# A change to a kernel

A Trainium2 kernel in Tile. Each change is traced through the code before it is run; then its result is given, and at the end why.

## The inputs

From the reference program:

~~~python
D_MODEL = 1024
BATCH = 1
SEQ = 512
DEPTH = 2
N_BRANCH = 4
MIX_W = D_MODEL // N_BRANCH
HEAD_DIM = 64
CONV_A_K = 31
NA_HEADS = MIX_W // HEAD_DIM
NA_ROWS = 8
NA_COLS = 16
GRID_W = 64
DIL_HEADS = MIX_W // HEAD_DIM
DIL_PAIRS = ((128, 1), (512, 4), (2048, 16))
SWA_Q_HEADS = MIX_W // HEAD_DIM
SWA_KV_HEADS = SWA_Q_HEADS // 2
SWA_WINDOW = 128
Q_BLOCK = 128
ROPE_THETA = 500000.0
ROPE_DIMS = HEAD_DIM // 4
D_FF = 2816
FFN_CONV_K = 3
EPS = 1e-6
NEG_INF = -1e30
IN_SIZES = (
    N_BRANCH * D_MODEL,
    2 * MIX_W,
    3 * NA_HEADS * HEAD_DIM,
    3 * DIL_HEADS * HEAD_DIM,
    SWA_Q_HEADS * HEAD_DIM,
    2 * SWA_KV_HEADS * HEAD_DIM,
)
N_IN = sum(IN_SIZES)
IN_SPLITS = [int(s) for s in np.cumsum(IN_SIZES)[:-1]]
kernel_name = 'hybrid_gated_parallel_encoder'
_drawn_inputs = setup_inputs
def setup_inputs(seed: int = 0) -> dict:
    key = jax.random.key(seed)
    ks = jax.random.split(key, 24)
    f32 = jnp.float32
    def nrm(k, shape, scale):
        return jax.random.normal(k, shape, f32) * scale
    def gain(k, shape):
        return 1.0 + 0.02 * jax.random.normal(k, shape, f32)
    return {
        'x': nrm(ks[0], (BATCH, SEQ, D_MODEL), 1.0),
        'g_mix': gain(ks[1], (DEPTH, D_MODEL)),
        'w_in': nrm(ks[2], (DEPTH, D_MODEL, N_IN), D_MODEL ** -0.5),
        'gate_b': nrm(ks[3], (DEPTH, N_BRANCH, D_MODEL), 0.01),
        'a_conv_w': nrm(ks[4], (DEPTH, CONV_A_K, MIX_W), CONV_A_K ** -0.5),
        'a_conv_b': nrm(ks[5], (DEPTH, MIX_W), 0.01),
        'a_ln_g': gain(ks[6], (DEPTH, MIX_W)),
        'a_ln_b': nrm(ks[7], (DEPTH, MIX_W), 0.01),
        'na_qn': gain(ks[8], (DEPTH, HEAD_DIM)),
        'na_kn': gain(ks[9], (DEPTH, HEAD_DIM)),
        'na_rpb': nrm(ks[10], (DEPTH, NA_HEADS, 2 * NA_ROWS - 1, 2 * NA_COLS - 1), 0.1),
        'dil_qn': gain(ks[11], (DEPTH, HEAD_DIM)),
        'dil_kn': gain(ks[12], (DEPTH, HEAD_DIM)),
        'swa_qn': gain(ks[13], (DEPTH, HEAD_DIM)),
        'swa_kn': gain(ks[14], (DEPTH, HEAD_DIM)),
        'swa_sink': nrm(ks[15], (DEPTH, SWA_Q_HEADS), 1.0),
        'w_branch': nrm(ks[16], (DEPTH, N_BRANCH, MIX_W, D_MODEL), MIX_W ** -0.5),
        'w_out': nrm(ks[17], (DEPTH, D_MODEL, D_MODEL), D_MODEL ** -0.5),
        'g_ffn': gain(ks[18], (DEPTH, D_MODEL)),
        'w_up': nrm(ks[19], (DEPTH, D_MODEL, 2 * D_FF), D_MODEL ** -0.5),
        'ffn_conv_w': nrm(ks[20], (DEPTH, FFN_CONV_K, 2 * D_FF), FFN_CONV_K ** -0.5),
        'ffn_conv_b': nrm(ks[21], (DEPTH, 2 * D_FF), 0.01),
        'w_down': nrm(ks[22], (DEPTH, D_FF, D_MODEL), D_FF ** -0.5),
    }
def setup_inputs(seed=0):
    import zlib
    import numpy as np
    out = dict(_drawn_inputs(seed))
    spreads = {}
    factors = {'g_mix': 4.214,
     'gate_b': 8.0,
     'a_conv_b': 5.786,
     'a_ln_g': 4.534,
     'a_ln_b': 8.0,
     'na_qn': 8.0,
     'na_kn': 8.0,
     'na_rpb': 5.194,
     'dil_qn': 8.0,
     'dil_kn': 8.0,
     'swa_qn': 8.0,
     'swa_kn': 8.0,
     'swa_sink': 8.0,
     'g_ffn': 2.801,
     'ffn_conv_b': 5.59}
    for name, (base, spread) in spreads.items():
        noise = np.random.default_rng([zlib.crc32(name.encode()), seed]).standard_normal(out[name].shape)
        drawn = base * np.exp(spread * noise) if base else spread * noise
        out[name] = __import__('jax').numpy.asarray(drawn.astype(out[name].dtype))
    for name, factor in factors.items():
        out[name] = (out[name] * factor).astype(out[name].dtype)
    return out
~~~

## The kernel

This version passes the check below. Parts that the changes do not touch are left out, as marked.

~~~python
from contextlib import ExitStack
from itertools import chain
import numpy as np
import concourse.bass as bass
from concourse import mybir
F32 = mybir.dt.float32
F32R = mybir.dt.float32r
I32 = mybir.dt.int32
AF = mybir.ActivationFunctionType
ALU = mybir.AluOpType
AX = mybir.AxisListType
PSUM = bass.MemoryType.PSUM
P = 128
L = 2
D = 1024
S = 512
KT = D // P
NB = S // P
DFF = 2816
NF = DFF // P
NP2 = 8
NK = NF - 2 * NP2
EPS = 1e-6
BIG = 1e30
EB = 4
LAG = 3
FIRST = 4000
_PAR = {}
_npar = 0
# ... lines 30 to 33 left out
NPAR = _npar
C_ID, C_ONE, C_COS, C_SIN, C_DIL, C_SWA = 0, 128, 136, 200, 264, 1160
NCST = 1544
NRES = C_DIL
WARM = 18
PHASE = 24
ORDER = (1, 2, 3, 0)
COL_A, COL_NA, COL_DIL, COL_SWA = 4096, 4608, 5376, 6144
def weight_units():
# ... lines 43 to 55 left out
    for d in range(8):
        units.append(('out', d, 1024))
    for i in range(NF):
        units.append(('up', i * P, 1024))
        units.append(('up', DFF + i * P, 1024))
    units.extend(('rows', (k0, h), 1024) for h in range(2) for k0 in range(0, NK, 2))
    units.extend(('quad', NK + 2 * j, 2048) for j in range(NP2))
    return units
UNITS = weight_units()
WLEN = sum(u[2] for u in UNITS) * P
def pack_weights(w_in, w_branch, w_out, w_up, w_down):
    out = np.empty((L, WLEN), np.float32)
    for l in range(L):
        off = 0
        for kind, a, n in UNITS:
# ... lines 71 to 87 left out
            dst.reshape(src.shape)[...] = src
    return out
def pack_params(i):
    out = np.empty((L, P, NPAR), np.float32)
    def put(l, name, arr):
        out[l, :, _PAR[name]:_PAR[name] + arr.shape[1]] = arr
    for l in range(L):
# ... lines 95 to 104 left out
        for name in ('na_qn', 'na_kn', 'dil_qn', 'dil_kn', 'swa_qn', 'swa_kn'):
            g = i[name][l]
            if not name.startswith('na'):
                rope.append(g[:16])
                g = np.concatenate([np.ones(16, np.float32), g[16:]])
# ... lines 110 to 112 left out
        put(l, 'sink', np.broadcast_to(i['swa_sink'][l], (P, 4)))
    return out
def na_tables(rpb):
    c_of = np.arange(S) // 8
    r_of = np.arange(S) % 8
    parts = []
    pad = np.concatenate([rpb.reshape(L, 4, -1), np.full((L, 4, 1), -BIG, np.float32)], -1)
    for blk, k0, k1 in ((1, 64, 320), (0, 0, 256), (3, 256, 512)):
        q = blk * P + np.arange(P)
        k = np.arange(k0, k1)
        cq, rq, ck, rk = c_of[q][:, None], r_of[q][:, None], c_of[k][None], r_of[k][None]
        cs = np.clip(cq - 8, 0, 48)
        ok = (ck >= cs) & (ck < cs + 16)
        idx = np.where(ok, (rk - rq + 7) * 31 + np.where(ok, ck - cq + 15, 0), 15 * 31)
        parts.append(pad[:, :, idx])
    return np.ascontiguousarray(np.concatenate(parts, -1), np.float32)
def constants():
    c = np.zeros((P, NCST), np.float32)
    c[:, C_ID:C_ID + P] = np.eye(P)
    c[:, C_ONE:C_ONE + 8] = 1.0
    p = np.arange(P)[:, None]
    d = np.arange(896)[None] - p - 384
    cnt = (np.abs(d) <= 64).astype(int) + ((d % 4 == 0) & (np.abs(d) <= 256)) + (d % 16 == 0)
    c[:, C_DIL:C_DIL + 896] = np.where(cnt > 0, np.log(np.maximum(cnt, 1)), -BIG)
    d = np.arange(384)[None] - P - p
    c[:, C_SWA:C_SWA + 384] = np.where(np.abs(d) <= 128, 0.0, -BIG)
    inv = np.power(500000.0, -(np.arange(0, 16, 2) / 16.0)).astype(np.float32)
    ang = (np.arange(S, dtype=np.float32)[:, None] * inv[None]).astype(np.float32).astype(np.float64)
    cos, sin = np.cos(ang), np.sin(ang)
    c[:, C_COS:C_COS + 64] = np.concatenate([cos, cos], 1).reshape(NB, P, 16).transpose(1, 0, 2).reshape(P, 64)
    c[:, C_SIN:C_SIN + 64] = np.concatenate([sin, -sin], 1).reshape(NB, P, 16).transpose(1, 0, 2).reshape(P, 64)
    return c
class Trunk:
    LOOK = 2
    def __init__(self, nc, tc, X0, xT, W, PAR, TB, CST, out):
        self.nc, self.tc = nc, tc
        self.X0, self.xT, self.W, self.PAR, self.TB, self.CST, self.out = X0, xT, W, PAR, TB, CST, out
    def weights(self, upto, ahead=3000, parts=1, queue=None):
        nc = self.nc
        while self.w_emitted < min(upto, len(self.w_list)):
            n, pieces = self.w_list[self.w_emitted]
            with self.tc.high_priority(offset=ahead):
                if n == 0:
                    n = 1024
                    raw = self.fp.tile([P, 1024], F32, name="w_raw", tag="w_more", bufs=2)
                else:
                    raw = self.wpool.tile([P, 1024], F32, name="w_raw", tag="w_raw", bufs=2)
                hi = self.wpool.tile([P, 1024], F32R, name="w_hi", tag="w_hi", bufs=3)
                lo = self.wpool.tile([P, 1024], F32R, name="w_lo", tag="w_lo", bufs=3)
# ... lines 162 to 176 left out
    def unit(self):
        self.weights(self.w_used + self.LOOK)
        self.w_used += 1
        return self.w_ready.pop(0)
    def mm(self):
        return self.psum.tile([P, 512], F32, name="mm", tag="mm", bufs=4)
    def aux(self):
        return self.psum.tile([P, 512], F32, name="aux", tag="aux", bufs=4)
    def prod(self, ps, wh, wl, xh, xl, start, stop):
        mm = self.nc.tensor.matmul
        mm(ps, lhsT=wh, rhs=xh, start=start, stop=False)
        mm(ps, lhsT=wh, rhs=xl, start=False, stop=False)
        self.last_mm = mm(ps, lhsT=wl, rhs=xh, start=False, stop=stop)
    def after_mm(self, ins):
        info = mybir.DependencyInfo(mybir.DependencyClass.NoSync, mybir.DependencyReason.SCHED_ONLY)
        self.tc.add_manual_dep(ins.ins, self.last_mm.ins.name, info, reason="pace")
    def first(self):
        return self.tc.high_priority(offset=FIRST)
    def block(self, ps):
        hi, lo = self.unit()
        for k in range(KT):
            s = slice(k * P, (k + 1) * P)
            self.prod(ps, hi[:, s], lo[:, s], self.Xh[k], self.Xl[k], k == 0, k == KT - 1)
            if k == KT // 2 - 1:
                self.tick()
    def rsqrt(self, pool, x, shape, y):
        v = self.nc.vector
        ii = pool.tile(shape, I32, name="rs_i", tag="rs_i", bufs=2)
        q = pool.tile(shape, F32, name="rs_q", tag="rs_q", bufs=2)
        v.tensor_single_scalar(ii, x.bitcast(I32), 1, ALU.logical_shift_right)
        v.tensor_scalar(y.bitcast(I32), ii, -1.0, float(0x5f3759df), ALU.mult, ALU.add)
        for _ in range(3):
            v.scalar_tensor_tensor(q, y, -0.5, y, ALU.mult, ALU.mult)
            v.tensor_tensor(q, q, x, ALU.mult)
            v.scalar_tensor_tensor(y, q, 1.5, y, ALU.add, ALU.mult)
    def par(self, name, i, rows=slice(None)):
        c = _PAR[name] + i
        return self.prm[rows, c:c + 1]
    def start_norm(self, g):
        self.gains = lambda d: self.par(g, d)
        self.sqacc = self.norm.tile([P, S + PHASE], F32, name="sqacc", tag="RB", bufs=1)[:, :S]
        self.Xh, self.Xl = [], []
    def norm_tile(self, d, xn, pool, lead=False):
        nc = self.nc
        g = self.gains(d)
        xh = self.xpool.tile([P, S], F32R, name=f"xh{d}", tag=f"xh{d}", bufs=1)
        xl = self.xpool.tile([P, S], F32R, name=f"xl{d}", tag=f"xl{d}", bufs=1)
# ... lines 224 to 234 left out
        else:
            sq = pool.tile([P, S], F32, name="sq", tag=self.sq_tag, bufs=2)
            nc.scalar.activation(sq, xn, AF.Square)
            nc.vector.tensor_tensor(self.sqacc, self.sqacc, sq, ALU.add)
    def finish_norm(self, delay, later=0, mid=0):
        nc = self.nc
        sqacc = self.sqacc
        self.rstd = self.norm.tile([P, NB], F32, name="rstd", tag="rstd", bufs=2)
        rstd = self.rstd
        def work():
# ... lines 245 to 250 left out
            with self.first():
                v = self.norm.tile([P, NB], F32, name="ms", tag="ms", bufs=2)
                nc.vector.tensor_scalar(v, ps[:, 0:NB], 1.0 / D, EPS, ALU.mult, ALU.add)
                self.rsqrt(self.norm, v, [P, NB], rstd)
            row = self.dram.tile([S], F32, name="row", tag="row", bufs=2)
# ... lines 256 to 262 left out
            self.RB = self.norm.tile([P, S + PHASE], F32, name="RB", tag="RB", bufs=1)[:, :S]
# ... lines 264 to 267 left out
    def glu(self):
        nc = self.nc
        for j in range(2):
            u = self.gp.tile([P, 542], F32, name="cv", tag="cv", bufs=4)
# ... lines 272 to 275 left out
            t = self.gp.tile([P, S], F32, name="t1", tag="t1", bufs=2)
            nc.vector.tensor_tensor(t, ps, self.RB, ALU.mult)
            th = self.gp.tile([P, S], F32, name="th", tag="th", bufs=3)
# ... lines 279 to 282 left out
            a = self.gp.tile([P, S], F32, name="t1", tag="t1", bufs=2)
# ... lines 284 to 287 left out
    def conv(self):
# ... lines 289 to 291 left out
        for j in range(2):
            u = self.glu_u[j]
            acc = self.gp.tile([P, 542], F32, name="cv", tag="cv", bufs=4)[:, :S]
# ... lines 295 to 302 left out
        mv = self.norm.tile([P, NB, 2], F32, name="mv", tag="mv", bufs=1)
        st = self.norm.tile([P, NB, 6], F32, name="bst", tag="bst", bufs=1)
# ... lines 305 to 316 left out
        ve = self.norm.tile([P, NB], F32, name="ms", tag="ms", bufs=2)
        v.tensor_scalar(ve, mv[:, :, 1], 1.0, EPS, ALU.mult, ALU.add)
        r = self.norm.tile([P, NB], F32, name="rln", tag="rln", bufs=1)
# ... lines 320 to 322 left out
        for h in range(2):
            un = self.gp.tile([P, 542], F32, name="cv", tag="cv", bufs=4)
# ... lines 325 to 332 left out
        for j in range(2):
# ... lines 334 to 338 left out
            z = self.gp.tile([P, 542], F32, name="cv", tag="cv", bufs=4)
            nc.scalar.activation(z[:, :S], ps, AF.Identity, scale=self.par('ln_g', j), bias=self.par('ln_b', j))
            th = self.gp.tile([P, S], F32, name="th", tag="th", bufs=3)
# ... lines 342 to 347 left out
    def y_tiles(self):
        return [self.gp.tile([P, 2, S], F32R, name=n, tag=n, bufs=2) for n in ("yh", "yl")]
    def token_major(self, evac, banks=None):
        pss = [(banks or self.mm)() for _ in range(NB)]
        mm = self.nc.tensor.matmul
        def prods(b, k):
            t, s = slice(b * P, (b + 1) * P), slice((k % 2) * S, (k % 2 + 1) * S)
            mm(pss[b], lhsT=self.Xh[k][:, t], rhs=hi[:, s], start=k == 0, stop=False)
            mm(pss[b], lhsT=self.Xh[k][:, t], rhs=lo[:, s], start=False, stop=False)
            self.last_mm = mm(pss[b], lhsT=self.Xl[k][:, t], rhs=hi[:, s], start=False, stop=k == KT - 1)
# ... lines 358 to 363 left out
        hi, lo = self.unit()
# ... lines 365 to 373 left out
    def qk_stats(self, Q, nq, nk, rope):
        nc = self.nc
        v = nc.vector
        H = nq + nk
        ss = self.ap.tile([P, NB, 8], F32, name="ss", tag="ss", bufs=2)
        Qv = [q[:, :H * 64].rearrange("p (h e) -> p h e", e=64) for q in Q]
        g = nc.gpsimd
        for b in range(NB):
            tag, bufs = ("e", EB) if rope is None else ("sqq", 2)
            sq = self.ap.tile([P, S], F32, name="sqq", tag=tag, bufs=bufs)
            nc.scalar.activation(sq[:, :H * 64], Q[b][:, :H * 64], AF.Square)
            v.tensor_reduce(ss[:, b, :H], sq[:, :H * 64].rearrange("p (h e) -> p h e", e=64), AX.X, ALU.add)
            if rope is not None:
                A = self.ap.tile([P, 8, 16], F32, name="rA", tag="rA", bufs=1)
                B = self.ap.tile([P, 8, 16], F32, name="rB", tag="rB", bufs=1)
# ... lines 389 to 404 left out
    def qk_norm(self, Q, nq, nk, gcol):
        nc = self.nc
        v = nc.vector
        QS, KH, KL = (self.ap.tile([P, 4, S], F32R, name=n, tag=n, bufs=1) for n in ("QS", "KH", "KL"))
# ... lines 409 to 412 left out
        def pair(j):
            ps = self.aux()
            for b in range(NB):
                nc.tensor.transpose(out=ps[:, b * P:(b + 1) * P], in_=Q[b][:, j * P:(j + 1) * P],
                                    identity=self.ident)
            return ps
        def split(ps, rows, g, hi, lo):
            src = nat(ps[rows])
            nc.scalar.activation(ord_(hi), src, AF.Copy, scale=g)
            v.scalar_tensor_tensor(ord_(lo), src, g, ord_(hi.bitcast(F32)), ALU.mult, ALU.subtract)
# ... lines 423 to 428 left out
        for n, todo in enumerate(steps):
# ... lines 430 to 442 left out
    def rsqrt8(self, ss, H):
        x = ss[:, :, :H]
        v = self.nc.vector
        y = self.ap.tile([P, NB, 8], F32, name="r8_y", tag="r8_y", bufs=2)
        q = self.ap.tile([P, NB, 8], F32, name="r8_q", tag="r8_q", bufs=1)
# ... lines 448 to 456 left out
    def new_Q(self):
        return [self.ap.tile([P, S], F32, name="Q", tag="Q", bufs=4) for _ in range(NB)]
    def new_V(self):
        return self.ap.tile([P, NB, 4, P], F32R, name="V", tag="V", bufs=2)
    def evac_v(self, V, b, ps, nh):
        nc = self.nc
        s = self.rstd[:, b:b + 1]
        src = ps.rearrange("p (h e) -> p h e", e=64)
        nc.scalar.activation(V[:, :nh, 0:64], src, AF.Copy, scale=s)
        nc.vector.scalar_tensor_tensor(V[:, :nh, 64:128], src, s, V[:, :nh, 0:64].bitcast(F32), ALU.mult,
                                       ALU.subtract)
    def evac_q(self, Q, n=S):
        def evac(b, ps):
            self.nc.scalar.activation(Q[b][:, :n], ps[:, :n], AF.Copy, scale=self.rstd[:, b:b + 1])
        return evac
    def project_qk(self):
        Q = self.new_Q()
        self.token_major(self.evac_q(Q))
        return Q
    def project_v(self, Vn, Vd):
        vn = self.ap.tile([P, 2, 2, 4, P], F32R, name="pt", tag="pt", bufs=2)
        turn = self.dram.tile([S // 8, 8, 4 * P], F32, name="turn", tag="turn", bufs=1)
        def evac(b, ps):
            t = vn[:, b // 2, b % 2]
            self.evac_v(t, b, ps[:, :256], 4)
            for e in range(2):
                self.nc.sync.dma_start(turn[:, 2 * b + e],
                                       t[64 * e:64 * e + 64].bitcast(F32).rearrange("p h x -> p (h x)"))
            self.evac_v(Vd[:, b], b, ps[:, 256:], 4)
        self.token_major(evac)
        self.Vs = [self.gp.tile([P, S], F32, name="mx", tag="mx", bufs=8).bitcast(F32R) for _ in range(3)]
# ... lines 488 to 492 left out
    def na_biases(self, l, wait):
        for _ in range(wait):
            yield
        mx = lambda: self.gp.tile([P, S], F32, name="mx", tag="mx", bufs=8)
        ends = [mx() for _ in range(4)]
        mids = [mx(), self.bias_tile()]
        for h in range(4):
            m = mids[h // 2][:, h % 2 * 256:(h % 2 + 1) * 256]
            self.nc.sync.dma_start(m, self.TB[l, h][:, 0:256])
            self.nc.sync.dma_start(ends[h], self.TB[l, h][:, 256:768])
            self.tabs[h] = (m, ends[h])
    def bias_tile(self, c=None, n=896):
        t = self.ap.tile([P, 896], F32, name="tab", tag="tab", bufs=1)
        if c is not None:
            self.nc.sync.dma_start(t[:, :n], self.CST[:, c:c + n])
        return t
    def project_swa(self, V):
        Q = self.new_Q()
        copy = self.evac_q(Q, 384)
        def evac(b, ps):
            copy(b, ps)
            self.evac_v(V[:, b], b, ps[:, 384:512], 2)
        self.token_major(evac)
        return Q
    def beside(self, g):
        done = []
        def work():
            yield from g
            done.append(True)
        def wait():
            while not done:
                yield
        self.side.append(work())
        return wait()
    def attention(self, kind, V, yi):
        nc = self.nc
        v = nc.vector
        QS, KH, KL = self.qk
        V = [V[:, b].rearrange("p h x -> p (h x)") for b in range(NB)]
# ... lines 532 to 538 left out
        def scores(h, i):
# ... lines 540 to 553 left out
            e = self.ap.tile([P, S], F32, name="e", tag="e", bufs=EB)
            mx = self.ap.tile([P, 1], F32, name="mx", tag="rl", bufs=4)
            nm = self.ap.tile([P, 1], F32, name="nm", tag="nm", bufs=4)
# ... lines 557 to 561 left out
            ls = self.ap.tile([P, 1], F32, name="ls", tag="ls", bufs=4)
            nc.scalar.activation(e[:, :n], e[:, :n], AF.Exp, bias=nm, accum_out=ls)
            if kind == 'swa':
                sk = self.ap.tile([P, 1], F32, name="sk", tag="sk", bufs=4)
                nc.scalar.activation(sk, self.par('sink', h), AF.Exp, bias=nm)
                nc.scalar.activation(ls, sk, AF.Identity, bias=ls)
            rl = self.ap.tile([P, 1], F32, name="rl", tag="rl", bufs=4)
# ... lines 569 to 571 left out
        def transposes(h, i, e):
            hf = i not in pairs[0]
            u = pairs[hf].index(i)
            if u == 0:
                pts[h, hf] = self.ap.tile([P, 2, 4, 256], F32R, name="pt", tag="pt", bufs=2)
# ... lines 577 to 590 left out
        def values(h, hf):
# ... lines 592 to 597 left out
            for n, (kb, qs) in enumerate(kbs):
# ... lines 599 to 601 left out
                if kind != 'dil':
                    nc.tensor.matmul(po.rearrange("p (t q) -> p t q", t=2)[:, :, qs], lhsT=vs, rhs=pt[:, :, kb, qs],
                                     start=n == 0, stop=last)
                    continue
                nc.tensor.matmul(po[:, qs], lhsT=vs, rhs=pt[:, 0, kb, qs], start=n == 0, stop=False)
                nc.tensor.matmul(po[:, qs], lhsT=vs, rhs=pt[:, 1, kb, qs], start=False, stop=last)
            if h % 2 == 0 and hf == 0:
                yfs[h // 2] = self.ap.tile([P, S], F32, name="yf", tag="yf", bufs=1)
# ... lines 610 to 613 left out
            tmp = self.ap.tile([64, 256], F32, name="ytmp", tag="ytmp", bufs=1)
            with self.first():
                nc.scalar.activation(tmp, po[64:128, :256], AF.Copy)
                v.tensor_tensor(rows, two(po[0:64, :256]), two(tmp), ALU.add)
                if kind != 'dil':
                    v.tensor_tensor(rows, two(po[0:64, 256:]), rows, ALU.add)
            if h % 2 == 1 and hf == 1:
                j = h // 2
                s_, oh, ol = yf, yh[:, j, :], yl[:, j, :]
                if kind == 'na':
                    s_ = yf.rearrange("p (c r) -> p r c", r=8)
                    oh, ol = (t.rearrange("p (r c) -> p r c", r=8) for t in (oh, ol))
                nc.scalar.activation(oh, s_, AF.Copy)
                v.tensor_tensor(ol, s_, oh.bitcast(F32), ALU.subtract)
        items = [(h, i) for h in range(4) for i in pairs[0] + pairs[1]]
        es, n = {}, len(items)
        for t in range(n + LAG + 2):
            if t >= LAG + 3 and (t - LAG) % 2 == 1:
                h, i = items[t - LAG - 3]
                values(h, i not in pairs[0])
            if LAG <= t < n + LAG:
                transposes(*items[t - LAG], es.pop(t - LAG))
            if t < n:
                es[t] = scores(*items[t])
            if t == n + LAG + 1:
                self.Y[yi] = (yh, yl)
            yield 'free' if t == n - 2 else None
    def gates(self, n):
        nc = self.nc
        v = nc.vector
        ths = []
        for d in range(8):
            ps = self.mm()
            self.block(ps)
            t1 = self.gp.tile([P, S], F32, name="t1", tag="t1", bufs=2)
            v.tensor_tensor(t1, ps, self.RB, ALU.mult)
            th = self.gp.tile([P, S], F32, name="th", tag="th", bufs=3)
            nc.scalar.activation(th, t1, AF.Tanh, scale=0.5, bias=self.gbh[:, n * 8 + d:n * 8 + d + 1])
            ths.append(th)
            self.tick()
            if d in (2, 6):
# ... lines 655 to 659 left out
    def branch(self, n, d, bu, th):
        nc = self.nc
        v = nc.vector
        while self.Y[n] is None:
            self.tick()
        yh, yl = self.Y[n]
# ... lines 666 to 669 left out
        if n == ORDER[0]:
            m = self.gp.tile([P, S], F32, name="mx", tag="mx", bufs=8)
            self.mixed.append(m)
            v.scalar_tensor_tensor(m, th, 1.0, ps, ALU.add, ALU.mult)
            return
        m = self.mixed[d]
        t = self.gp.tile([P, S], F32, name="t1", tag="t1", bufs=2)
        v.scalar_tensor_tensor(t, th, 1.0, ps, ALU.add, ALU.mult)
        (v if n == ORDER[3] and d >= 6 else nc.gpsimd).tensor_tensor(m, m, t, ALU.add)
        if n == ORDER[3]:
            mh = self.op.tile([P, S], F32R, name=f"mh{d}", tag=f"mh{d}", bufs=1)
            ml = self.op.tile([P, S], F32R, name=f"ml{d}", tag=f"ml{d}", bufs=1)
            nc.scalar.activation(mh, m, AF.Copy, scale=0.5)
            v.scalar_tensor_tensor(ml, m, 0.5, mh.bitcast(F32), ALU.mult, ALU.subtract)
            self.MH.append((mh, ml))
    def tick(self):
        for g in list(self.side):
            with self.tc.issue_after(self.last_mm.ins):
                r = next(g, 'end')
            if r == 'end':
                self.side.remove(g)
            if r in ('end', 'free') and g is self.head:
                self.head = None
                self.activate()
        return bool(self.side)
    def activate(self):
        if self.head is None and self.waiting:
            self.head = self.waiting.pop(0)
            self.side.append(self.head)
    def queue(self, g):
        self.waiting.append(g)
        self.activate()
    def finish(self, g):
        while g in self.side or g in self.waiting:
            self.tick()
    def update(self, d, ps, pool):
        nc = self.nc
        xr = pool.tile([P, S], F32, name="xr", tag="xr", bufs=2)
        nc.sync.dma_start(xr, self.xres[d])
        xn = pool.tile([P, S], F32, name="xn", tag="xn", bufs=2)
        nc.vector.tensor_tensor(xn, ps, xr, ALU.add)
        nc.sync.dma_start(self.xnew[d], xn)
        self.norm_tile(d, xn, pool)
    def new_res(self):
        return [self.dram.tile([P, S], F32, name=f"res{d}", tag=f"res{d}", bufs=2) for d in range(KT)]
    def ffn(self, l, last):
        nc = self.nc
        v = nc.vector
        U = []
        for i in range(4):
            u = self.fp.tile([P, 514 + (4 * PHASE if i == 3 else 0)], F32, name=f"U{i}", tag=f"U{i}", bufs=1)
            nc.gpsimd.memset(u[:, 0:1], 0.0)
            nc.gpsimd.memset(u[:, 513:514], 0.0)
            U.append(u)
        F = []
        self.load_quad(l, 0)
        for i in range(NF):
            ys, pss = [], []
            for s in range(2):
                pss.append(self.mm())
                self.block(pss[s])
                self.tick()
            if i > 0 and i % 2 == 0 and i // 2 <= NP2:
                with self.tc.issue_after(self.last_mm.ins):
                    self.weight_sums(l, i // 2 - 1)
            for s in range(2):
                c = i + s * NF
                ps = pss[s]
                u = U[(2 * i + s) % 4]
                v.tensor_tensor(u[:, 1:513], ps, self.RB, ALU.mult)
                y = self.fp.tile([P, S], F32, name=f"cy{s}", tag=f"cy{s}", bufs=2)
                w = lambda t: self.par('ffn_conv_w', c * 3 + t)
                nc.scalar.activation(y, u[:, 1:513], AF.Identity, scale=w(1), bias=self.par('ffn_conv_b', c))
                v.scalar_tensor_tensor(y, u[:, 0:512], w(0), y, ALU.mult, ALU.add)
                v.scalar_tensor_tensor(y, u[:, 2:514], w(2), y, ALU.mult, ALU.add)
                ys.append(y)
                if s == 0:
                    th = self.fp.tile([P, S], F32, name="fth", tag="fth", bufs=2)
                    nc.scalar.activation(th, y, AF.Tanh, scale=0.5)
                    v.scalar_tensor_tensor(y, th, 1.0, y, ALU.add, ALU.mult)
            f = ys[1]
            fh = self.fp.tile([P, S], F32R, name=f"fh{i}", tag=f"fh{i}", bufs=1)
            late = i >= NK
            fl = self.fp.tile([P, S], F32 if late else F32R, name=f"fl{i}", tag=f"fl{i}", bufs=1)
            if last and i % 2 == 1 and i // 2 < KT:
                self.turn_res(i // 2)
            if late:
                v.scalar_tensor_tensor(fl, ys[0], 0.5, f, ALU.mult, ALU.mult)
                F.append((fh, fl))
                continue
            v.tensor_tensor(f, f, ys[0], ALU.mult)
            nc.scalar.activation(fh, f, AF.Copy, scale=0.5)
            v.scalar_tensor_tensor(fl, f, 0.5, fh.bitcast(F32), ALU.mult, ALU.subtract)
            F.append((fh, fl))
        return F
    def turn_res(self, d):
        nc = self.nc
        xr = self.fp.tile([P, S], F32, name="xr", tag="xr", bufs=2)
        nc.sync.dma_start(xr, self.xres[d])
        xn = self.fp.tile([P, S], F32, name="xn", tag="xn", bufs=2)
        nc.vector.transpose(xn, xr)
        rows = self.resT.rearrange("(i a) c -> a i c", a=32)
        for q in range(4):
            nc.sync.dma_start(rows[:, :, d * P + 32 * q:d * P + 32 * q + 32],
                              xn[32 * q:32 * q + 32].rearrange("a (i b) -> a i b", b=32))
    def last_units(self, l):
        quad = lambda j, q: self.quads[l][j][:, q * S:(q + 1) * S]
        sums = lambda j, a, b: self.sums[l][j][:, a * S:b * S]
        units = []
        for j in range(NP2):
            units.append(lambda j=j: [quad(j, 0), sums(j, 0, 1)])
            units.append(lambda j=j: [sums(j, 1, 3)])
        for f in (lambda j: quad(j, 2), lambda j: sums(j, 3, 4), lambda j: quad(j, 3)):
            units.extend(lambda f=f, j=j: [f(j), f(j + 1)] for j in range(0, NP2, 2))
        self.w_list.extend((1024 * (n % 4 < 2), u) for n, u in enumerate(units))
    def load_quad(self, l, j):
        self.quad = [self.fp.tile([P, 1024], F32, name="quad", tag="w_more", bufs=2) for _ in range(2)]
        for q in range(2):
            self.nc.gpsimd.dma_start(self.quad[q], self.quads[l][j][:, q * 1024:(q + 1) * 1024])
    def weight_sums(self, l, j):
        v = self.nc.vector
        (b11, b12), (b21, b22) = ((t[:, :S], t[:, S:]) for t in self.quad)
        t3, t2 = (self.fp.tile([P, S], F32, name=f"t{n}", tag=f"s4{n}{j % 2 * 2}", bufs=1) for n in 'hl')
        self.after_mm(v.tensor_tensor(t3, b22, b12, ALU.subtract))
        v.tensor_tensor(b12, b12, b11, ALU.subtract)
        v.tensor_tensor(t2, b22, b12, ALU.subtract)
        v.tensor_tensor(b21, b21, t2, ALU.subtract)
        self.sums[l][j] = self.dram.tile([P, 4 * S], F32, name=f"sums{j}", tag=f"sums{j}", bufs=1)
        for n, t in enumerate((t2, b12, t3, b21)):
            self.nc.gpsimd.dma_start(self.sums[l][j][:, n * S:(n + 1) * S], t)
        if j + 1 < NP2:
            self.load_quad(l, j + 1)
    def split_pair(self, F, j, got):
        nc = self.nc
        v = nc.vector
        i = NK + 2 * j
        (ih, fi), (kh, fk) = F[i:i + 2]
        il, kl = (self.fp.tile([P, S], F32R, name=f"lo{t}", tag=t, bufs=n)
                  for t, n in ((("lo", 2),) * 2 if j == 0 else ((f"fl{i - 2}", 1), (f"fl{i - 1}", 1))))
        ah, al = (self.xpool.tile([P, S], F32R, name=f"{t}{j}", tag=f"{t}{j}", bufs=1) for t in ("xh", "xl"))
        if j % 2 == 0:
            got['b'] = [self.fp.tile([P, S], F32R, name=f"s4{n}{j}", bufs=1,
                                     tag=f"s4{n}{j}" if j < 4 else f"f{n}{(j - 4) // 2}") for n in 'hl']
        lo, hi = slice(0, 256), slice(256, 512)
        bh, bl = (t[:, (lo, hi)[j % 2]] for t in got['b'])
        a = self.fp.tile([P, S], F32, name="fth", tag="fth", bufs=2)
        def split(h, l, x):
            nc.scalar.activation(h, x, AF.Copy)
            v.tensor_tensor(l, x, h.bitcast(F32), ALU.subtract)
        v.tensor_tensor(a[:, lo], fi[:, hi], fk[:, hi], ALU.add)
        v.tensor_tensor(fi[:, hi], fi[:, lo], fi[:, hi], ALU.subtract)
        v.tensor_tensor(a[:, hi], a[:, lo], fi[:, lo], ALU.subtract)
        split(ih, il, fi)
        split(ah, al, a)
        split(kh, kl, fk)
        v.tensor_tensor(fk[:, lo], fk[:, lo], a[:, hi], ALU.subtract)
        split(bh, bl, fk[:, lo])
        cut = lambda h, l, c: [(h[:, c + b * P:c + (b + 1) * P], l[:, c + b * P:c + (b + 1) * P]) for b in range(2)]
        got[j] = {'a11': cut(ih, il, 0), 's3': cut(ih, il, 256), 'a12': cut(kh, kl, 0), 'a22': cut(kh, kl, 256),
                  's1': cut(ah, al, 0), 's2': cut(ah, al, 256), 's4': cut(bh, bl, 0)}
    def down(self, F, last):
        nc = self.nc
        v = nc.vector
        mm = nc.tensor.matmul
        def prod(ps, x, w, c, start, stop, again=False):
            cols = slice(c * S, (c + 1) * S)
            mm(ps, lhsT=x[0], rhs=w[0][:, cols], start=start, stop=False, skip_group_check=again)
            mm(ps, lhsT=x[0], rhs=w[1][:, cols], start=False, stop=False, skip_group_check=again)
            self.last_mm = mm(ps, lhsT=x[1], rhs=w[0][:, cols], start=False, stop=stop, skip_group_check=again)
        got, todo = {}, list(range(NP2))
        xt = {}
        names = [('U', i) for i in range(4)] + [('cy', 0), ('cy', 1)] * 2
        for h in range(2):
            pss = [(self.mm if h == 0 else self.aux)() for _ in range(NB)]
            for b in range(NB):
                kind, i = names.pop(0)
                w = 514 + (4 * PHASE if i == 3 else 0) if kind == 'U' else S
                t = self.fp.tile([P, w], F32, name=f"{kind}{i}", tag=f"{kind}{i}", bufs=1 if kind == 'U' else 2)
                xt[b, h] = t[:, :S]
                if last:
                    nc.sync.dma_start(xt[b, h], self.resT[b * P:(b + 1) * P, h * S:(h + 1) * S])
            for k0 in range(0, NK, 2):
                w = self.unit()
                for b, k in ([(b, k) for b in range(NB) for k in range(2)] if k0 + 2 == NK else
                             [(b, k) for k in range(2) for b in range(NB)]):
                    t = slice(b * P, (b + 1) * P)
                    prod(pss[b], [f[:, t] for f in F[k0 + k]], w, k, k0 + k == 0, k0 + k == NK - 1)
                    if k0 + k == NK - 1 and last:
                        v.tensor_tensor(xt[b, h], pss[b], xt[b, h], ALU.add)
                    elif k0 + k == NK - 1:
                        nc.scalar.activation(xt[b, h], pss[b], AF.Copy)
                if todo:
                    self.split_pair(F, todo.pop(0), got)
        A, B = ([self.mm() for _ in range(2)] for _ in range(2))
        E, C = ([self.aux() for _ in range(2)] for _ in range(2))
        for j in range(NP2):
            while len(got) < 3 or j not in got or todo and todo[0] <= j:
                self.split_pair(F, todo.pop(0), got)
            if todo:
                self.split_pair(F, todo.pop(0), got)
            for ops in (((A, 'a11', 0), (B, 's2', 1)), ((C, 's1', 0), (E, 's3', 1))):
                w = self.unit()
                for banks, x, c in ops:
                    for b in range(2):
                        prod(banks[b], got[j][x][b], w, c, j == 0, j == NP2 - 1)
        u = [self.fp.tile([P, S], F32, name="xn", tag="xn", bufs=2) for _ in range(2)]
        for b in range(2):
            nc.scalar.activation(u[b], A[b], AF.Copy)
        for b in range(2):
            v.tensor_tensor(u[b], u[b], B[b], ALU.add)
# ... lines 880 to 882 left out
        for b in range(2):
            for t in (xt[2 + b, 1], xt[b, 1], xt[2 + b, 0]):
                v.tensor_tensor(t, t, u[b], ALU.add)
            if last:
                self.store(xt, 2 + b, 1)
        for banks, x, n, h in ((A, 'a12', 0, 0), (E, 'a22', 2, 0), (C, 's4', 0, 1)):
            end = NP2 - 4 * (banks is C)
            for j in range(0, end, 2):
                w = self.unit()
                for e in range(2):
                    for b in range(2):
                        prod(banks[b], got[j + e][x][b], w, e, False, j + e == NP2 - 1, True)
                if banks is C and not last:
                    for d in (j, j + 1):
                        self.update(d, self.turn_back(xt, d), self.fp)
            ws = [self.unit() for _ in range(end, NP2, 2)]
            for b in range(2):
                for j in range(end, NP2):
                    prod(banks[b], got[j][x][b], ws[(j - end) // 2], j % 2, False, j == NP2 - 1, True)
                v.tensor_tensor(xt[n + b, h], xt[n + b, h], banks[b], ALU.add)
                if last:
                    self.store(xt, n + b, h)
        def rest():
            for d in range(4, KT):
                self.update(d, self.turn_back(xt, d), self.fp)
                if d % 2 == 1:
                    yield
        if not last:
            self.side.append(rest())
    def turn_back(self, xt, d):
        ps = self.mm()
        for b in range(NB):
            self.nc.tensor.transpose(out=ps[:, b * P:(b + 1) * P],
                                     in_=xt[b, d // 4][:, d % 4 * P:(d % 4 + 1) * P], identity=self.ident)
        return ps
    def store(self, xt, b, h):
        self.nc.sync.dma_start(self.out[b * P:(b + 1) * P, h * S:(h + 1) * S], xt[b, h])
    def run(self):
        nc, tc = self.nc, self.tc
        with ExitStack() as st:
            pool = lambda name, **k: st.enter_context(tc.tile_pool(name=name, bufs=1, **k))
            self.const = pool("const")
            self.xpool = pool("xparts")
            self.wpool = pool("weights")
            self.norm = pool("norm")
            self.psum = pool("psum", space=PSUM)
            self.dram = pool("dram", space=bass.MemoryType.DRAM)
            self.w_list = []
            self.quads, self.sums = [], []
            for l in range(L):
# ... lines 933 to 940 left out
                self.quads.append(quads)
                self.sums.append([None] * NP2)
                self.last_units(l)
            self.w_emitted = self.w_used = 0
            self.first_hi = None
            self.w_ready = []
            self.side, self.waiting, self.head = [], [], None
            self.cst = self.const.tile([P, NRES], F32, name="cst", tag="cst", bufs=1)
            self.ident = self.cst[:, C_ID:C_ID + P]
            self.prm = self.const.tile([P, NPAR], F32, name="prm", tag="prm", bufs=1)
            warm = self.const.tile([P, 1], F32, name="warm", tag="warm", bufs=1)
            with tc.tile_pool(name="first", bufs=1, reuse_waits="tile") as first:
                z = first.tile([P, 256], F32R, name="zero", tag="zero", bufs=1)
# ... lines 954 to 960 left out
                x0 = first.tile([P, KT + S], F32, name="x0", tag="x0", bufs=1)
                self.gains = lambda d: x0[:, d:d + 1]
                for d in range(KT):
                    if d == 0:
                        xn = x0[:, KT:]
                        for s in (slice(0, KT + 256), slice(KT + 256, KT + S)):
                            nc.sync.dma_start(x0[:, s], self.X0[:, s])
                    else:
                        xn = first.tile([P, S], F32, name="xn", tag="xn", bufs=7)
# ... lines 970 to 979 left out
                self.finish_norm(7, 10)
            self.xres = [self.X0[:, KT:]] + [self.xT[d] for d in range(KT - 1)]
            for l in range(L):
                self.layer(l)
    def load_prm(self, l):
        self.prm = self.const.tile([P, NPAR], F32, name="prm", tag="prm", bufs=1)
        self.nc.sync.dma_start(self.prm, self.PAR[l])
    def layer(self, l):
        tc = self.tc
        last = l == L - 1
        self.Y, self.mixed, self.MH, self.glu_u = [None] * 4, [], [], []
        with tc.tile_pool(name="gate", bufs=1, reuse_waits="tile") as self.gp:
            with tc.tile_pool(name="attn", bufs=1, reuse_waits="tile") as self.ap:
                self.scratch = lambda: self.gp.tile([P, S], F32, name="raw", tag="t1", bufs=2)
                pss = self.token_major(None, self.aux) if l == 0 else self.early
                Q = self.new_Q()
                for b in range(NB):
                    self.evac_q(Q)(b, pss[b])
                with self.first():
                    for _ in self.qk_stats(Q, 4, 4, None):
                        pass
                self.derive_params()
                V = self.new_V()
                self.tabs = [None] * 4
                self.queue(chain(self.na_biases(l, 3 if l else 5), self.qk_norm(Q, 4, 4, 0),
                                 self.attention('na', V, 1)))
                Vd = self.new_V()
                self.project_v(V, Vd)
                Q = self.project_qk()
# ... lines 1009 to 1012 left out
                V = self.new_V()
                Q = self.project_swa(V)
                ready = self.beside(self.qk_stats(Q, 4, 2, 2))
                self.queue(chain(ready, self.qk_norm(Q, 4, 2, 4), self.attention('swa', V, 3)))
                for n in ORDER[:3]:
                    self.gates(n)
                while self.side:
                    self.tick()
            with tc.tile_pool(name="outp", bufs=1, reuse_waits="tile") as self.op:
                self.gates(ORDER[3])
                self.xnew = self.new_res()
                self.start_norm('g_ffn')
                for d in range(0, KT, 2):
                    cuts = (0, KT - 2, KT) if d == 0 else (0, KT)
                    pss, ws = [self.mm(), self.mm()], []
                    for k0, k1 in zip(cuts, cuts[1:]):
                        for e in range(2):
                            if k0 == 0:
                                ws.append(self.unit())
                            hi, lo = ws[e]
                            for k in range(k0, k1):
                                s = slice(k * P, (k + 1) * P)
                                self.prod(pss[e], hi[:, s], lo[:, s], self.MH[k][0], self.MH[k][1], k == 0,
                                          k == KT - 1)
                            if k1 == KT:
                                self.update(d + e, pss[e], self.op)
                self.xres = self.xnew
                self.finish_norm(1)
        if last:
            self.resT = self.dram.tile([S, D], F32, name="resT", tag="resT", bufs=1)
        with tc.tile_pool(name="ffn", bufs=1, reuse_waits="tile") as self.fp:
            self.scratch = lambda: self.fp.tile([P, S], F32, name="raw", tag="cy0", bufs=2)
            F = self.ffn(l, last)
            if last:
                self.down(F, True)
                return
            self.load_prm(l + 1)
            self.xnew = self.new_res()
            self.sq_tag = "fth"
            self.start_norm('g_mix')
            self.down(F, False)
            self.finish_norm(5, 8, 4)
            self.early = self.token_major(None, self.aux)
            self.xres = self.xnew
            self.sq_tag = "sq"
    def derive_params(self):
        nc = self.nc
        gb = self.const.tile([P, 32], F32, name="gbh", tag="gbh", bufs=2)
        o = _PAR['gate_b']
        nc.vector.tensor_scalar(gb, self.prm[:, o:o + 32], 0.5, None, ALU.mult)
        self.gbh = gb
        o = _PAR['qkg']
        qg = self.const.tile([P, 6], F32, name="qg", tag="qg", bufs=2)
        for t in range(6):
            nc.vector.tensor_scalar(qg[:, t:t + 1], self.prm[:, o + t:o + t + 1], 0.125 if t % 2 == 0 else 1.0,
                                    None, ALU.mult)
        self.qg = qg
        o = _PAR['ropeg']
        self.rope_c, self.rope_s = [], []
        for t in range(4):
            g = self.prm[:, o + 16 * t:o + 16 * t + 16].unsqueeze(1).broadcast_to([P, NB, 16])
            for c0, lst, nm in ((C_COS, self.rope_c, 'rc'), (C_SIN, self.rope_s, 'rs')):
                r = self.const.tile([P, NB, 16], F32, name=f"{nm}{t}", tag=f"{nm}{t}", bufs=1)
                nc.vector.tensor_tensor(r, self.cst[:, c0:c0 + 64].rearrange("p (b e) -> p b e", b=NB), g, ALU.mult)
                lst.append(r)
def kernel(**inputs):
    import concourse.bacc as _bacc
    import concourse.tile as _tile
    from concourse.bass_utils import run_bass_kernel_spmd as _run
    i = {k: np.asarray(a) for k, a in inputs.items()}
    arrays = {
        'X0': np.concatenate([i['g_mix'][0].reshape(KT, P).T, i['x'][0].T[:P]], 1),
        'xT': np.ascontiguousarray(i['x'][0].T.reshape(KT, P, S)[1:]),
        'W': pack_weights(i['w_in'], i['w_branch'], i['w_out'], i['w_up'], i['w_down']),
        'PAR': pack_params(i),
        'TB': na_tables(i['na_rpb']),
        'CST': constants(),
    }
    nc = _bacc.Bacc("TRN2", target_bir_lowering=False, num_devices=1)
    args = [nc.dram_tensor(k, a.shape, F32, kind="ExternalInput").ap() for k, a in arrays.items()]
    out = nc.dram_tensor("out", (S, D), F32, kind="ExternalOutput").ap()
    with _tile.TileContext(nc) as tc:
        Trunk(nc, tc, *args, out).run()
    r = _run(nc, [arrays], core_ids=[0])
    return np.asarray(r.results[0]["out"]).reshape(1, S, D)
~~~

## The check

Each version is built for the chip and then run in the instruction-level simulator with its race detector on. The run must end, and the outputs must be finite and agree with the reference within bounds. A version can fail by a data race, a semaphore race, a deadlock, NaN or inf, wrong values, a read of memory that it has not written, or a refusal by the build. The simulator fills memory that was never written with NaN and refuses most reads of bytes that still belong to an earlier tile. Tile gives a tile its slot at its first write; tiles of one tag take their slots in the order in which the code first writes them, while other ready work may be reordered; a deadlock over slots is found when the kernel is built. The race detector takes semaphore waits and drains, with what follows from them, as order. Queue order serves between TensorE's matmuls and transposes, except in the row-tile case below; on another engine it does not order a compute instruction's write after an earlier compute instruction's read, whatever the distance. It also counts as data races, when nothing orders them, two engines on one PSUM bank and 32-partition quadrant, reads included; two matmuls from different row tiles of one tiling mode into one bank and quadrant; and two Pool instructions in which different Q7 cores both read or both write the same 16 partitions, the cores being counted from each operand's start partition. A wait on an engine's compute instruction covers its earlier compute instructions. Most reads of SBUF or PSUM bytes last written under another tensor's name are refused, padding included.

## Change 1, to the kernel above

~~~diff
--- before.py
+++ after.py
@@ -18,8 +18,9 @@
 NB = S // P
 DFF = 2816
 NF = DFF // P
-NP2 = 8
+NP2 = 10
 NK = NF - 2 * NP2
+EARLY = 4
 EPS = 1e-6
 BIG = 1e30
 EB = 4
@@ -721,7 +722,7 @@
             nc.gpsimd.memset(u[:, 0:1], 0.0)
             nc.gpsimd.memset(u[:, 513:514], 0.0)
             U.append(u)
-        F = []
+        F, self.got = [], {}
         self.load_quad(l, 0)
         for i in range(NF):
             ys, pss = [], []
@@ -744,23 +745,25 @@
                 v.scalar_tensor_tensor(y, u[:, 2:514], w(2), y, ALU.mult, ALU.add)
                 ys.append(y)
                 if s == 0:
-                    th = self.fp.tile([P, S], F32, name="fth", tag="fth", bufs=2)
-                    nc.scalar.activation(th, y, AF.Tanh, scale=0.5)
-                    v.scalar_tensor_tensor(y, th, 1.0, y, ALU.add, ALU.mult)
+                    si = self.fp.tile([P, S], F32, name="fth", tag="fth", bufs=2)
+                    nc.scalar.activation(si, y, AF.Silu)
+                    ys[0] = si
             f = ys[1]
-            fh = self.fp.tile([P, S], F32R, name=f"fh{i}", tag=f"fh{i}", bufs=1)
-            late = i >= NK
-            fl = self.fp.tile([P, S], F32 if late else F32R, name=f"fl{i}", tag=f"fl{i}", bufs=1)
             if last and i % 2 == 1 and i // 2 < KT:
                 self.turn_res(i // 2)
-            if late:
-                v.scalar_tensor_tensor(fl, ys[0], 0.5, f, ALU.mult, ALU.mult)
+            if i >= NK:
+                fl = self.fp.tile([P, S], F32, name=f"fl{i}", tag=f"fl{i}", bufs=1)
+                v.tensor_tensor(fl, f, ys[0], ALU.mult)
+                F.append((None, fl))
+            else:
+                fh, fl = (self.fp.tile([P, S], F32R, name=f"{n}{i}", tag=f"{n}{i}", bufs=1) for n in ("fh", "fl"))
+                v.tensor_tensor(f, f, ys[0], ALU.mult)
+                nc.scalar.activation(fh, f, AF.Copy)
+                v.tensor_tensor(fl, f, fh.bitcast(F32), ALU.subtract)
                 F.append((fh, fl))
-                continue
-            v.tensor_tensor(f, f, ys[0], ALU.mult)
-            nc.scalar.activation(fh, f, AF.Copy, scale=0.5)
-            v.scalar_tensor_tensor(fl, f, 0.5, fh.bitcast(F32), ALU.mult, ALU.subtract)
-            F.append((fh, fl))
+            j = (i - NK) // 4 - 1
+            if i >= NK + 4 and (i - NK) % 4 == 0 and j < EARLY:
+                self.split_pair(F, j, self.got)
         return F
     def turn_res(self, d):
         nc = self.nc
@@ -799,20 +802,31 @@
             self.nc.gpsimd.dma_start(self.sums[l][j][:, n * S:(n + 1) * S], t)
         if j + 1 < NP2:
             self.load_quad(l, j + 1)
+    def pair_tags(self, j):
+        i = NK + 2 * j
+        x = [f"x{n}{d}" for d in range(KT) for n in 'hl']
+        own = [f"fh{i}", f"fh{i + 1}"]
+        late = [f"fh{NF - 6 + n}" for n in range(6)]
+        hi = {NP2 - 3: x[12:14], NP2 - 2: x[14:16], NP2 - 1: ["fh1", "fl1"]}.get(j, own)
+        lo = ["lo", "lo"] if j == 0 else [f"fl{i - 2}", f"fl{i - 1}"]
+        a = (["e0", "e1"], ["e2", "e3"], late[0:2], late[2:4])[j] if j < EARLY else x[2 * (j - EARLY):][:2]
+        s4 = (["e4", "e5"], late[4:6], ["s4h0", "s4l0"], ["s4h2", "s4l2"], ["fh0", "fl0"])[j // 2]
+        return hi + lo + a + s4
     def split_pair(self, F, j, got):
         nc = self.nc
         v = nc.vector
         i = NK + 2 * j
-        (ih, fi), (kh, fk) = F[i:i + 2]
-        il, kl = (self.fp.tile([P, S], F32R, name=f"lo{t}", tag=t, bufs=n)
-                  for t, n in ((("lo", 2),) * 2 if j == 0 else ((f"fl{i - 2}", 1), (f"fl{i - 1}", 1))))
-        ah, al = (self.xpool.tile([P, S], F32R, name=f"{t}{j}", tag=f"{t}{j}", bufs=1) for t in ("xh", "xl"))
+        fi, fk = F[i][1], F[i + 1][1]
+        def tile(t):
+            pool = self.xpool if t[0] == 'x' else self.fp
+            return pool.tile([P, S], F32R, name=f"p{t}", tag=t, bufs=2 if t == "lo" else 1)
+        tags = self.pair_tags(j)
+        ih, kh, il, kl, ah, al = (tile(t) for t in tags[:6])
         if j % 2 == 0:
-            got['b'] = [self.fp.tile([P, S], F32R, name=f"s4{n}{j}", bufs=1,
-                                     tag=f"s4{n}{j}" if j < 4 else f"f{n}{(j - 4) // 2}") for n in 'hl']
+            got['b'] = [tile(t) for t in tags[6:]]
         lo, hi = slice(0, 256), slice(256, 512)
         bh, bl = (t[:, (lo, hi)[j % 2]] for t in got['b'])
-        a = self.fp.tile([P, S], F32, name="fth", tag="fth", bufs=2)
+        a = self.fp.tile([P, S], F32, name="sum", tag="xr" if j < EARLY else "fth", bufs=2)
         def split(h, l, x):
             nc.scalar.activation(h, x, AF.Copy)
             v.tensor_tensor(l, x, h.bitcast(F32), ALU.subtract)
@@ -836,7 +850,7 @@
             mm(ps, lhsT=x[0], rhs=w[0][:, cols], start=start, stop=False, skip_group_check=again)
             mm(ps, lhsT=x[0], rhs=w[1][:, cols], start=False, stop=False, skip_group_check=again)
             self.last_mm = mm(ps, lhsT=x[1], rhs=w[0][:, cols], start=False, stop=stop, skip_group_check=again)
-        got, todo = {}, list(range(NP2))
+        got, todo = self.got, list(range(EARLY, NP2))
         xt = {}
         names = [('U', i) for i in range(4)] + [('cy', 0), ('cy', 1)] * 2
         for h in range(2):
@@ -863,8 +877,6 @@
         A, B = ([self.mm() for _ in range(2)] for _ in range(2))
         E, C = ([self.aux() for _ in range(2)] for _ in range(2))
         for j in range(NP2):
-            while len(got) < 3 or j not in got or todo and todo[0] <= j:
-                self.split_pair(F, todo.pop(0), got)
             if todo:
                 self.split_pair(F, todo.pop(0), got)
             for ops in (((A, 'a11', 0), (B, 's2', 1)), ((C, 's1', 0), (E, 's3', 1))):
@@ -1088,7 +1100,7 @@
         'TB': na_tables(i['na_rpb']),
         'CST': constants(),
     }
-    nc = _bacc.Bacc("TRN2", target_bir_lowering=False, num_devices=1)
+    nc = _bacc.Bacc("TRN2", target_bir_lowering=False, num_devices=1, dynamic_dma_scratch_size=4096)
     args = [nc.dram_tensor(k, a.shape, F32, kind="ExternalInput").ap() for k, a in arrays.items()]
     out = nc.dram_tensor("out", (S, D), F32, kind="ExternalOutput").ap()
     with _tile.TileContext(nc) as tc:
~~~

### Trace

1. The hunks in order.
 - Constants: `NP2` goes 8 to 10, so `NK` goes 6 to 2; `EARLY = 4` is new.
 - `ffn`, start: `self.got` is a new dict.
 - `ffn`, body: Silu into tag `fth`; late blocks get only an F32 `fl{i}`; `split_pair` runs for j = 0..3 inside `ffn`.
 - `pair_tags` and `split_pair`: slots come from tag lists (`fh*`, `fl*`, `lo`, `e0`..`e5`, `s4*`, `xh*`/`xl*`); `a` moves to `xr` for early pairs.
 - `down`, start: `got, todo = self.got, list(range(EARLY, NP2))`.
 - `down`, pair loop: the catch-up `while` goes.
 - `Bacc`: `dynamic_dma_scratch_size=4096`.
 - Left alone, but dependent on `NP2`: `weight_units`, `last_units`, `weight_sums`, and the last loops of `down`.

2. Are the weight streams still consistent? `weight_sums` runs for even i with `i // 2 <= 10`, so i = 2..20 and j = 0..9: ten sums, all traced before `down`. Rows: two units (h = 0, 1), and `down` takes one per h. `last_units` appends 20 units for the first products, then 3 × 5. The consumer takes 2 per j over 10 j, then 5 for A, 5 for E, and for C 3 plus 2. The counts agree; the packing lines are left out.

3. Space. New tags are `e0`..`e5`, each 512 × 4 = 2048 bytes, 12288 bytes per partition. The `fh0`..`fh21`, `fl*`, `lo`, `s4*` and `x*` tags were all there before, at the same size; `fh16`..`fh21` are now reached through `late`. The Trainium skill's SBUF page gives the descriptor scratch as 16 KiB; cut to 4096, it returns 12288 bytes. Growth and saving cancel exactly.

4. Silu and operands. `nc.scalar.activation(si, y, AF.Silu)` reads and writes F32 in SBUF, and Silu is a listed function. The old path built (tanh(y/2)+1)·y, which is 2·silu(y), and later scaled by 0.5. The new one drops both factors: `AF.Copy` without scale, and a plain subtract for `fl`. The values match. `ys[0] = si` follows its append, and `si` is read in the same trip.

5. Early pairs. `i >= NK + 4 and (i - NK) % 4 == 0` gives i = 6, 10, 14, 18 with j = 0, 1, 2, 3 (i = 22 does not occur). Pair j reads F[2+2j] and F[3+2j]: at i = 6 blocks 2 and 3, at i = 18 blocks 8 and 9. All are written. `F[i][1]` is the F32 `fl` in both cases.

6. Do the tags collide?
 - `hi`: j = 0..6 use fh2..fh15; j = 7 xh6/xl6; j = 8 xh7/xl7; j = 9 fh1/fl1.
 - `a`: e0..e3, fh16..fh19, then xh0/xl0 (j = 4) to xh5/xl5 (j = 9).
 - `s4`: e4/e5, fh20/fh21, s4h0/s4l0, s4h2/s4l2, fh0/fl0.
 - `lo` for j ≥ 1 takes the previous pair's `fl` slots, whose last reads are in that pair's split.
 No two live tiles share a slot. The `x*` tags are first taken at j = 4, in `down`, after the last `self.block`. `fh0`, `fl0`, `fh1` and `fl1` are taken at j = 8 and 9, after both h passes of the rows products.

7. Does dropping the `while` leave a pair missing? With NK = 2 the rows loop makes one trip per h, splitting 4 and 5. Then j = 0 splits 6, j = 1 splits 7, j = 2 splits 8 and j = 3 splits 9. Every `got[j]` exists when it is read.

8. The last loops of `down`, at NP2 = 10. `end = NP2 - 4 * (banks is C)` was 4 for C and is now 6. So `for j in range(0, end, 2)` gives j = 0, 2, 4, where it gave 0, 2. Inside it stands:
 `if banks is C and not last: for d in (j, j + 1): self.update(d, self.turn_back(xt, d), self.fp)`.
 In layer 0 that updates d = 0, 1, 2, 3, 4, 5. Afterwards `rest` does `for d in range(4, KT)`: 4, 5, 6, 7. Tiles 4 and 5 are updated twice.

9. Is the first update of d = 4, 5 at least of finished data? `turn_back` reads `xt[b, d // 4]`, so `xt[b, 1]`. For b = 0, 1 the C product is added only after that loop, at `v.tensor_tensor(xt[n + b, h], xt[n + b, h], banks[b], ALU.add)`. The first updates therefore carry partial values, and `norm_tile` runs on them. By the printed `self.sqacc` add, squares of d = 4, 5 would enter the sum twice.

10. What happens to the slots? `norm_tile` makes `xh{d}` and `xl{d}` with bufs=1 and `start_norm` sets `self.Xh, self.Xl = [], []`. The line that fills the lists is left out, though `Xh[k]` must be filled per call, the list being empty; filling by append is the reading that fits. The list then holds ten entries in the order 0, 1, 2, 3, 4, 5, 4, 5, 6, 7. `Xh[4]` is the first xh4 tile, and `Xh[6]` is the second xh4 tile.

11. Who releases the first xh4 tile? Its readers include `token_major` right after `down` and the later `Xh[4]` products of layer 1 up to its `start_norm('g_ffn')`. The second xh4 tile takes its slot only when all of those are done. But each accumulation group reads `Xh[4]` and then `Xh[6]`: `self.block` goes k = 0..7 into one bank. The first group cannot finish without the second tile, and its bank is not freed before then. The last readers of `Xh[4]` come groups later, with four `mm` and four `aux` slots. The second tile waits for those readers, and they wait for groups that need the second tile. That is a cycle over slots, on every schedule.

12. Remaining places. In the A and E loops `end` is 10, so `ws` is empty and the inner `range(end, NP2)` makes no trip. In C the five units are taken in order. The smaller DMA scratch still serves the `nc.gpsimd` loads; the Trainium skill does not say what ring size they need.

13. Weighing. The double update of d = 4, 5 is certain in layer 0. If the lists are appended to, the forecast is a cycle over the bufs=1 `xh4`/`xl4` slots, found when the kernel is built and so before any value is computed. If the left-out line fills them otherwise, wrong values from the doubled and premature squares would be next. The tag lists, the space and the Silu rewrite hold.

Verdict before the run: it deadlocks (chance of passing: 4 in 100).

### Result

The version deadlocked.

~~~text
DeadlockException: Deadlock detected!
Tile xh4_7467 (needed by I-7469, InstActivation from kernel.py::229) is waiting for a slot of tag 'xh4' (without tag= or offset=, a tile's tag is its name) of pool 'xparts' (bufs=1); all of that tag's slots are held by xh4_7371.
Tile xh5_7484 (needed by I-7486, InstActivation from kernel.py::229) is waiting for a slot of tag 'xh5' (without tag= or offset=, a tile's tag is its name) of pool 'xparts' (bufs=1); all of that tag's slots are held by xh5_7388.
Tile xn_7510 (needed by I-7511, InstTensorTensor from kernel.py::711) is waiting for a slot of tag 'xn' (without tag= or offset=, a tile's tag is its name) of pool 'ffn' (bufs=2); all of that tag's slots are held by xn_7464, xn_7481.
Tile w_hi_7761 (needed by I-7764, InstActivation from kernel.py::173) is waiting for a slot of tag 'w_hi' (without tag= or offset=, a tile's tag is its name) of pool 'weights' (bufs=3); all of that tag's slots are held by w_hi_7568, w_hi_7620, w_hi_7729.
Tile w_raw_7881 (needed by I-7884, InstDMACopy from kernel.py::169) is waiting for a slot of tag 'w_raw' (without tag= or offset=, a tile's tag is its name) of pool 'weights' (bufs=2); all of that tag's slots are held by w_raw_7760, w_raw_7833.
If the tiles on a line above must be live at the same time, raise bufs= for their tag or give some of them another tag.
  line 1106, in kernel: with _tile.TileContext(nc) as tc:
~~~

## Trying a fix

Steps 8 and 11 found it: `end` is 6 for C, so `down` updates d = 4, 5 before `rest` does. xh4_7467 and xh5_7484 are the second tiles, held off by xh4_7371 and xh5_7388; the full `xn`, `w_hi` and `w_raw` slots follow from that.

~~~diff
--- before.py
+++ after.py
@@ -905,5 +905,5 @@
                     for b in range(2):
                         prod(banks[b], got[j + e][x][b], w, e, False, j + e == NP2 - 1, True)
-                if banks is C and not last:
+                if banks is C and not last and j < KT // 2:
                     for d in (j, j + 1):
                         self.update(d, self.turn_back(xt, d), self.fp)
~~~

The loop still issues C products for j = 0, 2, 4, but updates only d = 0..3, whose `xt[b, 0]` is complete; `rest` then updates 4..7 once each, after the C sum. Two units remain in `ws`, as before, within `bufs=3`. Space does not change. What could still show is an overrun of the exactly balanced space or trouble from the 4096-byte DMA scratch; the pair tags and their lifetimes recount cleanly, so a pass is likely. Chance of passing: 84 in 100.

The patched version passed the check.

The run confirms that updating d = 0 to 3 in the C loop and 4 to 7 in `rest` removes the deadlock, and that the space and the scratch of 4096 pass this check; the patched version was not run on a chip. That the `xn`, `w_hi` and `w_raw` waits follow from the double update is likely, since they went with it. The patch cures the fault for the check and gives up no part of the change.

## Why change 1 failed

All slots of a tag being held, a new tile of it must wait until one of the held ones is released; that is the rule in the message. Before the change `end` was 4 for C, so the loop covered d = 0 to 3 and `rest` the others, and each `xh{d}` had one new tile in this pass. That the first tiles stay held because `Xh` lists them as extra entries is likely, the line that fills it being left out.

On a chip. The build stops while the instructions are being ordered, so no program exists and nothing reaches a chip.

The trace in hindsight. The forecast was right. Step 8 decided it, and steps 10 and 11 carried it to the bufs=1 slots, resting on the left-out line that fills `Xh`.

Step 6 holds: `hi` at j = 7 and 8 takes xh6/xl6 and xh7/xl7, while `a` from j = 4 takes xh0/xl0 to xh5/xl5, so no collision follows.

The pass of the patched version settles, for the check, the doubts over the 4096-byte scratch setting, the tag lists and the Silu form. The patch also removes the early update of d = 4 and 5 that step 9 found.

To carry over. When a constant such as `NP2` changes, rerun every loop whose bound derives from it and whose index also serves another purpose, here `d` in `update`, and check that it still meets the fixed range, `range(4, KT)`, that completes it.
